# A change to a kernel

A Trainium2 kernel in raw Bass. Each change is traced through the code before it is run; then its result is given, and at the end why.

## The inputs

From the reference program:

~~~python
D_MODEL = 2048
BATCH = 1
SEQ = 256
DEPTH = 2
CHUNK = 64
N_MIXERS = 2
Q_BLOCK = 128
MLA_HEADS = 16
QK_NOPE = 128
QK_ROPE = 64
V_HEAD = 128
Q_LORA = 512
KV_LORA = 512
ROPE_THETA = 10000.0
MLA_QK = QK_NOPE + QK_ROPE
MLA_WIDTH = MLA_HEADS * V_HEAD
MLA_IN = Q_LORA + KV_LORA + QK_ROPE + MLA_WIDTH
ML_HEADS = 8
ML_QK = 128
ML_V = 256
ML_QK_WIDTH = ML_HEADS * ML_QK
ML_WIDTH = ML_HEADS * ML_V
CONV_W = 4
ML_IN = 2 * ML_QK_WIDTH + 2 * ML_WIDTH + 2 * ML_HEADS + ML_WIDTH
ALPHA = (2 * DEPTH) ** 0.25
BETA = (8 * DEPTH) ** -0.25
EPS = 1e-6
DEPTH_2 = 1
HEAD_DIM = 128
N_HEADS_A = D_MODEL // 256
N_KV_A = max(1, N_HEADS_A // 4)
N_HEADS_B = D_MODEL // 256
GRID_W = 64
NA_ROWS = 8
NA_COLS = 16
ROPE_AXIS_DIM = HEAD_DIM // 2
D_FF = -(-(8 * D_MODEL) // (3 * 256)) * 256
NORM_EPS = 1e-6
D_IN = sum(IN_SPLITS)
_drawn_inputs = setup_inputs
def setup_inputs(seed=0):
    out = dict(first_inputs(seed))
    for name, value in second_inputs(seed + 1).items():
        if name != "x":
            out[name + "_2"] = value
    return out
def setup_inputs(seed=0):
    import zlib
    import numpy as np
    out = dict(_drawn_inputs(seed))
    spreads = {}
    factors = {'mla_q_norm': 8.0,
     'mla_kv_norm': 8.0,
     'ml_conv_b': 8.0,
     'ml_head_norm': 8.0,
     'b_ada_2': 3.21,
     'norm1_w_2': 8.0,
     'q_norm_w_2': 8.0,
     'k_norm_w_2': 8.0,
     'nat_rpb_2': 8.0,
     'norm2_w_2': 3.644}
    for name, (base, spread) in spreads.items():
        noise = np.random.default_rng([zlib.crc32(name.encode()), seed]).standard_normal(out[name].shape)
        drawn = base * np.exp(spread * noise) if base else spread * noise
        out[name] = __import__('jax').numpy.asarray(drawn.astype(out[name].dtype))
    for name, factor in factors.items():
        out[name] = (out[name] * factor).astype(out[name].dtype)
    return out
~~~

## The kernel

This version passes the check below. Parts that the changes do not touch are left out, as marked.

~~~python
from contextlib import ExitStack
import concourse.bass as bass
from concourse import mybir
import numpy as np
ALU = mybir.AluOpType
ACT = mybir.ActivationFunctionType
AX_X = mybir.AxisListType.X
F32 = mybir.dt.float32
F32R = mybir.dt.float32r
I32 = mybir.dt.int32
P = 128
SEQ = 256
# ... lines 13 to 16 left out
HALF = 512
# ... lines 18 to 27 left out
GRID_W, NA_COLS, REL_R, REL_C = 64, 16, 6, 31
# ... lines 29 to 62 left out
TURN_PLAN = (
    "c:dve kr@0:act krt@0:act krT@0:act z1@1:act cT@0:split8 qr@1:act qn0@0:act qn1@1:act qrT@0:dve kn0@1:dve "
    "kn1@0:act v0@1:act v1@0:act z0@1:act mo0@1:dve mo1@0:dve "
    "ada1a@1:act x1Ta@1:split5 mlq@0:taps8 x1Tb:split4 mlk@1:taps8 mv0:act gates:dve mv1@1:act mo_0:act mo_1:act mz0:act mz1@0:act "
    "yTa:split8 lo0:dve yTb:split8 lo1@1:dve "
    "biasa:act biasb:act ada1:dve hTa@1:split5 qa:act hTb:split4 kva@1:act qb:act kb:act g1@1:act qaT@1:act kaT@1:act vb@0:act "
# ... lines 69 to 87 left out
LAST_BLOCK = {"c": B_Z, "z1": B_QR, "qr": B_QN, "qn0": B_QN + 4, "qn1": B_KN, "kn0": B_KN + 4, "kn1": B_V,
# ... lines 89 to 98 left out
BANKS_BEFORE = {_name: 4 * _n for _n, _name in enumerate(
    ("cT", "x1Ta", "x1Tb", "yTa", "yTb", "hTa", "hTb", "mTa", "mTb", "h2Ta", "h2Tb"))}
# ... lines 101 to 104 left out
ADA_BESIDE = {"z1": 16, "kv": 12, "z0": 16, "mo0": 16, "mo1": 14, "mlq": 0, "mlk": 4, "mv0": 16, "mv1": 20, "mo_0": 18,
# ... lines 106 to 135 left out
def two_block_kernel(nc, positions, x, xT, pack, const, gate_b, qk_norm, rpbT, mla_w_in, mla_w_qb, mla_w_kvb,
# ... lines 137 to 140 left out
    with ExitStack() as ctx:
# ... lines 142 to 213 left out
        ones = at("ones", 204.5, [P, P])
# ... lines 215 to 260 left out
        ps = ctx.enter_context(nc.psum_tensor("ps", [P, 8 * HALF], F32))
        w_landed = [sem(f"w_landed{i}") for i in range(RING)]
        hi_ready, lo_ready = sem("hi_ready"), sem("lo_ready")
        block_done = sem("block_done")
# ... lines 265 to 303 left out
        def grp(name):
            return GROUP[name] * 4 * HALF
        def T(name, tok, w=COLS):
            g = grp(name) + tok * 2 * HALF
# ... lines 308 to 451 left out
        def _(pool):
# ... lines 453 to 507 left out
            pool.wait_ge(tile_split, SPLIT_BASE["hTa"] + 5)
# ... lines 509 to 517 left out
        def _(act):
# ... lines 519 to 545 left out
            def turn(name):
                act.wait_ge(*complete(name))
                return grp(name)
# ... lines 549 to 565 left out
            def operand_part(names, part, event, gain, shift):
                name = names[part]
                g = grp(name)
# ... lines 569 to 610 left out
            def key_rope_before(b):
                if b == 9:
                    act.wait_ge(*complete("kr"))
                    nc.scalar.copy(krf[:, :], ps[0:ROPE, grp("kr"):grp("kr") + SEQ]).then_inc(freed_sem["act"], 1)
# ... lines 615 to 623 left out
            each_tok("z1", lambda t: z_tok[:, t, COLS:], ACT.Silu)
            g = grp("cT")
# ... lines 626 to 691 left out
            whole("ada1a", mods[:, 0, :], width=16)
# ... lines 693 to 700 left out
            def conv_before(q):
                g = grp(("mlq", "mlk")[q])
# ... lines 703 to 758 left out
            for name, k0, b0, b1 in (("yTa", 0, 3, 8), ("yTb", 8, 8, 16)):
                for k in range(8):
                    if k % 2 == 0:
                        bank_turned(name, k // 2)
                    o = grp(name) + k * SEQ
# ... lines 764 to 791 left out
            operand_part(("hTa", "hTb"), 0, "h_full", *modulated)
            rest_blocks(B_QA, 4, 8)
            operand_part(("hTa", "hTb"), 1, "h_full", *modulated)
# ... lines 795 to 864 left out
            for name in ("mTa", "mTb"):
                g = grp(name)
# ... lines 867 to 891 left out
            def ffn_hi(p):
                act.wait_ge(ev("ffn_turned"), p + 1)
                g = grp(f"ffn{p}")
# ... lines 895 to 928 left out
        def _(dve):
# ... lines 930 to 977 left out
            def turn(name):
                dve.wait_ge(*complete(name))
                return grp(name)
# ... lines 981 to 983 left out
            def rsqrt(n, scale, src, event=None, at=0):
                a, y, t = ra[:, at:at + n], ry[:, at:at + n], rt[:, at:at + n]
                if n == 1:
# ... lines 987 to 990 left out
                    for _i in range(3):
# ... lines 992 to 994 left out
                        if event is not None and _i == 2:
# ... lines 996 to 1004 left out
                for _i in range(3):
# ... lines 1006 to 1008 left out
                    if event is not None and _i == 2:
# ... lines 1010 to 1065 left out
            nc.vector.memset(ones[:, :], 1.0).then_inc(ev("ones"), 1)
# ... lines 1067 to 1122 left out
            rest(B_Z, 16, "z1", [skip] * 9 + [rope_k])
            first3(B_QR)
            g = grp("cT")
# ... lines 1126 to 1171 left out
            def mla_gated(h):
                after(inverse[h])
                dve.wait_ge(A1["summed"], h + 1)
                if h == 0:
                    dve.wait_ge(freed_sem["act"], FREED["z1"][1])
# ... lines 1177 to 1220 left out
            def quarter(name, tok, c, event):
                dve.wait_ge(*event)
                for cc in c:
                    xs = X[:, tok, COLS + cc * HALF:COLS + (cc + 1) * HALF]
                    o = grp(name) + (2 * tok + cc) * HALF
# ... lines 1226 to 1268 left out
            def conv_before(q):
                g = grp(("mlq", "mlk")[q])
# ... lines 1271 to 1392 left out
            def split_y(name, k0):
                for k in range(8):
                    dve.wait_ge(M2["hi"], k0 + (k | 1) + 1)
                    o = grp(name) + k * SEQ
# ... lines 1397 to 1582 left out
            for name in ("mTa", "mTb"):
                g = grp(name)
# ... lines 1585 to 1623 left out
            def ffn_product(p):
                up = gate_up(grp(f"ffn{p}"))[:, :, 1, :]
# ... lines 1626 to 1628 left out
            def ffn_lo(p):
                g = grp(f"ffn{p}")
# ... lines 1631 to 1665 left out
            def last_quarter(c):
                dve.wait_ge(*(complete("down1") if c else (ev("down1_three"), 1)))
                cols_ = slice(COLS + c * HALF, COLS + (c + 1) * HALF)
                o = grp("down1") + (2 + c) * HALF
# ... lines 1670 to 1682 left out
        def _(pe):
            mm = nc.tensor.matmul
            def start(name):
# ... lines 1686 to 1688 left out
                return grp(name)
            def done(ins):
                ins.then_inc(turn_done, 1)
            def token_part(g, n_rows, H, L, b, tok, per_block=1, sub=0, cs=None, row=None):
                k = b * per_block + sub
                xh, xl = (m[:, k if row is None else row, tok * P:(tok + 1) * P] for m in (H, L))
                for x, w, first in ((xh, hi, k == 0), (xh, lo, False), (xl, hi, False)):
                    for c in cs or range(COLS // per_block // HALF):
                        o = g + (2 * tok + c) * HALF
                        c0 = (sub + c) * HALF
                        ins = mm(ps[:, o:o + HALF], x, w[:, b % RING, c0:c0 + HALF], start=first,
                                 stop=(k == n_rows - 1 and x is xl), skip_group_check=True)
                return ins
            def token_major(name, n0, nb, H, L, need=None, width=COLS, per_block=1, blocks=None,
                            then=lambda b: None, half_done=False):
                b0, b1 = blocks or (0, nb)
                g = start(name) if b0 == 0 else grp(name)
                for b in range(b0, b1 - RING if half_done else b1):
                    pe.wait_ge(lo_ready, n0 + b + 1)
                    for sub in range(per_block):
                        if need is not None:
                            pe.wait_ge(*need(b * per_block + sub))
                        for tok in range(TOK):
                            ins = token_part(g, nb * per_block, H, L, b, tok, per_block, sub)
                    ins.then_inc(block_done, 1)
                    then(b)
                if half_done:
                    for b in range(b1 - RING, b1):
                        pe.wait_ge(lo_ready, n0 + b + 1)
                        if need is not None:
                            pe.wait_ge(*need(b))
                        ins = token_part(g, nb, H, L, b, 0)
                    ins.then_inc(ev(name + "_half"), 1)
                    if half_done == "quarters":
                        for b in range(b1 - RING, b1):
                            ins = token_part(g, nb, H, L, b, 1, cs=(0,))
                        ins.then_inc(ev(name + "_three"), 1)
                    for b in range(b1 - RING, b1):
                        token_part(g, nb, H, L, b, 1, cs=(1,) if half_done == "quarters" else None) \
                            .then_inc(block_done, 1)
            def feature_block(g, k, j, H, L, first, last):
                for m in range(8):
                    for w, x, lead in ((hi, H, True), (hi, L, False), (lo, H, False)):
                        o = g + m * SEQ
                        ins = mm(ps[:, o:o + SEQ], w[:, j, m * P:(m + 1) * P], x(k),
                                 start=first and lead and m % 2 == 0, stop=last and w is lo, skip_group_check=True)
                ins.then_inc(block_done, 1)
            def feature_major(name, n0, nb, H, L, need=None, blocks=None):
                b0, b1 = blocks or (0, RING)
                g = start(name) if b0 == 0 else grp(name)
                for b in range(b0, b1):
                    pe.wait_ge(lo_ready, n0 + b + 1)
                    if need is not None:
                        pe.wait_ge(*need(b))
                    feature_block(g, b, b % RING, lambda k: H[:, k, :], lambda k: L[:, k, :], b == 0, b == nb - 1)
                if nb > RING and blocks is None:
                    with pe.Fori(1, nb // RING) as gg:
                        for j in range(RING):
                            pe.wait_ge(lo_ready, RING * gg + (n0 + j + 1))
                            feature_block(g, RING * gg + j, j, lambda k: H[:, bass.ds(k, 1), :].rearrange(flat),
                                          lambda k: L[:, bass.ds(k, 1), :].rearrange(flat), False, True)
            def small_linear(name, n, count):
                g = start(name)
                pe.wait_ge(ev("small_lo"), count)
                for k in range(KD):
                    for w, x in ((small_hi, XH), (small_hi, XL), (small_lo, XH)):
                        ins = mm(ps[0:n, g:g + SEQ], w[:, k, 0:n], x[:, k, :],
                                 start=(k == 0 and w is small_hi and x is XH),
                                 stop=(k == KD - 1 and w is small_lo), skip_group_check=True)
                done(ins)
            def transposes(name, tiles, waits={}):
                g = start(name)
                for n, (o, src) in enumerate(tiles):
                    if n in waits:
                        pe.wait_ge(*waits[n])
                    ins = nc.tensor.transpose(ps[0:src.shape[1], g + o:g + o + P], src, ident[:, :])
                    if name in BANKS_BEFORE and n % 4 == 3:
                        ins.then_inc(tiles_turned, 1)
                if name not in BANKS_BEFORE:
                    done(ins)
            def turn_first(name, src, ready, order):
                g = grp(name)
                ends = order[3::4] if order[0][1] != order[1][1] else order[1::2] if order[0][1] == TOK - 1 else ()
                for k, tok in order:
                    if k == 0:
                        pe.wait_ge(*ready[tok])
                    o = g + k * SEQ + tok * P
                    ins = nc.tensor.transpose(ps[:, o:o + P], src[:, tok, k * P:(k + 1) * P], ident[:, :])
                    if (k, tok) in ends:
                        ins.then_inc(tiles_turned, 1)
            def chunks_ready(name):
                return lambda k: (tile_split, SPLIT_BASE[name] + (k + 1 if k < 2 else k // 2 + 2))
# ... lines 1781 to 1787 stand in the diff
                    small_linear("kr", ROPE, 1)
                if b == 7:
                    g = start("krt")
                    pe.wait_ge(ev("ident"), 16)
                    pe.wait_ge(freed_sem["act"], FREED["kr"][1])
                    for tok in range(TOK):
                        ins = nc.tensor.transpose(ps[:, g + 2 * tok * HALF:g + 2 * tok * HALF + ROPE],
                                                  krf[:, tok * P:(tok + 1) * P], ident[0:ROPE, 0:ROPE])
                    done(ins)
                if b == 13:
                    pe.wait_ge(ev("k_roped"), 1)
                    transposes("krT", [(tok * P, krr_tok[:, tok].rearrange(flat)) for tok in range(TOK)])
            token_major("z1", B_Z, 16, XH, XL, then=key_rope_after)
            transposes("cT", operand_tiles(c_tok, 0))
            token_major("qr", B_QR, 4, CH, CL, lambda k: (tile_split, k + 1))
            for q in range(2):
                feature_major(f"qn{q}", B_QN + 4 * q, 4, CH, CL)
            CHv, CLv = CH[:, 4:8, :], CL[:, 4:8, :]
            pe.wait_ge(ev("q_roped"), 2)
            transposes("qrT", [(k * SEQ + tok * P, qrr_tok[:, tok, 2 * k:2 * k + 2, :].rearrange(flat))
                               for k in range(8) for tok in range(TOK)])
            for q in range(2):
                feature_major(f"kn{q}", B_KN + 4 * q, 4, CHv, CLv, lambda k: (tile_split, k + 5))
            for q in range(2):
                token_major(f"v{q}", B_V + 4 * q, 4, CHv, CLv)
            def mla_scores(h):
                if h:
                    pe.wait_ge(A1["exped"], h)
                else:
                    pe.wait_ge(ev("krT_zero"), 2)
                    pe.wait_ge(freed_sem["act"], FREED["v1"][1])
                hd = mla_head(h)
                for blk, (o, nk) in enumerate(MLA_UNITS):
                    t = slice(blk * P, (blk + 1) * P)
                    dst = ps[:, mla_score + o:mla_score + o + nk]
                    mm(dst, qT[:, hd, t], kT[:, hd, 0:nk], start=(blk == 0), stop=False, skip_group_check=True)
                    ins = mm(dst, qrT[:, hd // 2, t], krT[:, hd % 2, 0:nk], start=False, stop=True,
                             skip_group_check=True)
                ins.then_inc(A1["scored"], 1)
            def mla_turns(h):
                pe.wait_ge(A1["exped"], h + 1)
                if h:
                    pe.wait_ge(A1["copied"], h)
                for n in range(3):
                    ins = nc.tensor.transpose(ps[:, mla_turned + n * P:mla_turned + (n + 1) * P],
                                              prob[:, h % 2, n * P:(n + 1) * P], ident[:, :])
                ins.then_inc(A1["turned"], 1)
            def mla_values(h):
                pe.wait_ge(A1["copied"], h + 1)
                if h:
                    pe.wait_ge(A1["scaled"], h)
                hd = mla_head(h)
                for n, (tok, keys) in enumerate(((0, 0), (1, 0), (1, 1))):
                    o = mla_value + tok * P
                    ins = mm(ps[:, o:o + P], probT[:, n * P:(n + 1) * P], v_tok[:, keys, hd * P:(hd + 1) * P],
                             start=(n == 0), stop=(tok == keys), skip_group_check=True)
                ins.then_inc(A1["summed"], 1)
            def mla_backs(h):
                pe.wait_ge(A1["scaled"], h + 1)
                if h:
                    pe.wait_ge(A1["lo"], h)
                for tok in range(TOK):
                    ins = nc.tensor.transpose(ps[:, mla_back + tok * P:mla_back + (tok + 1) * P],
                                              y_tok[:, (2 * h + tok) % 4, :], ident[:, :])
                ins.then_inc(A1["backed"], 1)
            def mla_step(k, part):
                if part == 0:
                    if 1 <= k < MLA_H + 1:
                        mla_turns(k - 1)
                    if k < MLA_H:
                        mla_scores(k)
                else:
                    if 2 <= k < MLA_H + 2:
                        mla_backs(k - 2)
                    if 1 <= k < MLA_H + 1:
                        mla_values(k - 1)
            def z_part(b, tok):
                if tok == 0:
                    pe.wait_ge(lo_ready, B_Z0 + b + 1)
                ins = token_part(grp("z0"), 16, XH, XL, b, tok)
                if tok:
                    ins.then_inc(block_done, 1)
                elif b == 15:
                    ins.then_inc(ev("z0_half"), 1)
            def out_part(b, tok):
                if tok == 0:
                    pe.wait_ge(lo_ready, B_MO + b + 1)
                    pe.wait_ge(A1["lo"], b + 1)
                if b == 0 and tok == 0:
                    pe.wait_ge(ev("z0_freed0"), 1)
                if b == 0 and tok == 1:
                    pe.wait_ge(freed_sem["act"], FREED["z0"][1])
                ins = token_part(grp("mo0"), 16, YH, YL, b, tok, row=mla_head(b))
                if tok:
                    ins.then_inc(block_done, 1)
            start("z0")
            for slot in range(16):
                if slot < 12:
                    for tok in range(TOK):
                        z_part(slot, tok)
                else:
                    tok, pair = divmod(slot - 12, 2)
                    for b in (12 + 2 * pair, 13 + 2 * pair):
                        z_part(b, tok)
                mla_step(slot // 2, slot % 2)
            for slot in range(16):
                for part in range(2):
                    if slot < RING:
                        out_part(2 * (slot % 2) + part, slot // 2)
                    else:
                        out_part(slot, part)
                    mla_step(8 + slot, part)
            pe.wait_ge(A1["lo"], MLA_H)
            token_major("mo1", B_MO + 16, 16, YH, YL, half_done="quarters")
            def ada_columns(name, vecs, units, between=None):
                g = start(name)
                pe.wait_ge(ada_used, 16 * units)
                for n, vec in enumerate(vecs):
# ... lines 1906 to 1916 stand in the diff
            x1_tiles = chunks_ready("x1Ta")
            feature_major("mlq", B_CONV, 16, XH, XL, x1_tiles, blocks=(0, 5))
            pe.wait_ge(ev("normed0"), 2)
            pe.wait_ge(ev("normed1"), 2)
            transposes("x1Tb", operand_tiles(X, 8))
            feature_major("mlq", B_CONV, 16, XH, XL, x1_tiles, blocks=(5, 16))
            feature_major("mlk", B_CONV + 16, 16, XH, XL)
            token_major("mv0", B_VOZ, 16, XH, XL, then=lambda b: small_linear("gates", 40, 2) if b == 13 else None)
            for n, name in enumerate(("mv1", "mo_0", "mo_1")):
                token_major(name, B_VOZ + 16 * (n + 1), 16, XH, XL)
            def prepare_heads():
                pe.wait_ge(freed_sem["act"], FREED["mo_1"][1])
                pe.wait_ge(ev("exp_m"), 1)
                for n, src in enumerate((gi, gF)):
                    for tok in range(TOK):
                        o = 6 * HALF + 16 * n + 8 * tok
                        ins = nc.tensor.transpose(ps[:, o:o + 8], src[:, tok * P:(tok + 1) * P], ident[0:8, 0:8])
                ins.then_inc(M2["prep"], 1)
                pe.wait_ge(ev("select"), 16)
                pe.wait_ge(ev("qk"), 16)
            def head_scores(h):
                if h >= 1:
                    pe.wait_ge(M2["arg"], h)
                b = 4 * HALF
                mm(ps[:, b:b + SEQ], select[:, h, :], ge[:, :], start=True, stop=True,
                   skip_group_check=True).then_inc(M2["bc"], 1)
                if h >= 1:
                    pe.wait_ge(M2["w"], h)
                b = 5 * HALF
                kk, qq = qkT[:, h, 1, :], qkT[:, h, 0, :]
                mm(ps[:, b:b + SEQ], kk[:, 0:P], qq, start=True, stop=True, skip_group_check=True)
                mm(ps[:, b + SEQ:b + SEQ + P], kk[:, P:SEQ], qq[:, P:SEQ], start=True, stop=True,
                   skip_group_check=True).then_inc(M2["st"], 1)
            def head_values(h):
                pe.wait_ge(M2["w"], h + 1)
                d = decay[:, h % 2, :]
                for tok in range(TOK):
                    if h >= 1:
                        pe.wait_ge(M2["h"], 2 * (h - 1) + tok + 1)
                    else:
                        pe.wait_ge(M2["prepc"], 1)
                    b = (6 + tok) * HALF
                    parts = [(d[:, 0:P], 0)] if tok == 0 else [(d[:, P:SEQ], 0), (d[:, SEQ:SEQ + P], 1)]
                    for n, (w, s) in enumerate(parts):
                        ins = mm(ps[:, b:b + ML_V + 1], w, mv[:, s, h, :], start=(n == 0),
                                 stop=(n == len(parts) - 1), skip_group_check=True)
                    ins.then_inc(M2["pv"], 1)
            def heads_after(b):
                if b == 0:
                    prepare_heads()
                if b % 4 == 0:
                    head_scores(b // 4)
                if b % 4 == 3:
                    head_values(b // 4)
            token_major("mz0", B_VOZ + 64, 16, XH, XL, then=heads_after)
            token_major("mz1", B_VOZ + 80, 16, XH, XL, then=lambda b: heads_after(16 + b))
            pe.wait_ge(M2["w"], ML_H)
            pe.wait_ge(M2["y"], 8)
            transposes("yTa", operand_tiles(oz, 0), {8: (M2["h"], 15), 12: (M2["h"], 16)})
            y_tiles = lambda k: (tile_split, SPLIT_BASE["yTa"] + k + 1)
            token_major("lo0", B_LO, 16, XH, XL, y_tiles, blocks=(0, 6))
            pe.wait_ge(M2["y"], 16)
            transposes("yTb", operand_tiles(oz, 8))
            token_major("lo0", B_LO, 16, XH, XL, y_tiles, blocks=(6, 16))
            token_major("lo1", B_LO + 16, 16, XH, XL, half_done=True)
            def ada_row(name, units):
                g = start(name)
                pe.wait_ge(ada_used, 16 * units)
                for n in range(4):
                    ins = mm(ps[:, g + n * HALF:g + (n + 1) * HALF], ones[:, :], acc_g[:, n * HALF:(n + 1) * HALF],
                             start=True, stop=True, skip_group_check=True)
                done(ins)
            pe.wait_ge(ev("toep_r"), 1)
            pe.wait_ge(ev("rel_parts"), 1)
# ... lines 1991 to 1996 stand in the diff
                             rel_parts[:, :, :].rearrange(flat), start=True, stop=True, skip_group_check=True)
                done(ins)
            h_ready = [(ev("h_norm0"), 1), (ev("h_norm1"), 1)]
            first_token, second_token = ([(k, tok) for k in range(8)] for tok in range(TOK))
            ada_columns("ada1", (1,), 8)
            start("hTa")
            turn_first("hTa", h_norm, h_ready, first_token)
            turn_first("hTa", h_norm, h_ready, second_token)
            h_tiles = chunks_ready("hTa")
            token_major("qa", B_QA, 16, XH, XL, h_tiles, blocks=(0, 5))
            for tok in range(TOK):
                pe.wait_ge(ev(f"h_norm{tok}"), 2)
            transposes("hTb", operand_tiles(h_norm, 8))
            token_major("qa", B_QA, 16, XH, XL, h_tiles, blocks=(5, 16))
            token_major("kva", B_KVA, 8, XH, XL, per_block=2)
            feature_major("qb", B_QB, 16, XH, XL)
            feature_major("kb", B_KB, 16, XH, XL)
            def vb_after(b):
                if b == 6:
                    ada_row("g1", 12)
                if b == 9:
                    pe.wait_ge(ev("qk_roped"), 2)
                    transposes("qaT", [(h * SEQ + tok * P, qa_tok[:, tok, h, :]) for h in range(N_A)
                                       for tok in range(TOK)])
                if b == 11:
                    pe.wait_ge(ev("qk_roped"), 4)
                    transposes("kaT", [(h * SEQ + tok * P, kva_tok[:, tok, h, :]) for h in range(N_KV)
                                       for tok in range(TOK)])
            token_major("vb", B_VB, 16, XH, XL, then=vb_after)
            def blk_step(i):
                if i == 0:
                    pe.wait_ge(freed_sem["act"], FREED["vb"][1])
                if i < 32:
                    h, t = (i % 16) // 2, slice(i % 2 * P, (i % 2 + 1) * P)
                    q, k = (qbT[:, h, t], kbT[:, h, :]) if i < 16 else (qaT[:, h, t], kaT[:, h // (N_A // N_KV), :])
                    if i >= 2:
                        pe.wait_ge(A3["exped"], i - 1)
                    o = score_slot(i)
                    mm(ps[:, o:o + SEQ], q, k, start=True, stop=True, skip_group_check=True).then_inc(A3["scored"], 1)
                if i >= 4 and i % 2 == 0:
                    h = (i - 4) // 2
                    pe.wait_ge(A3["copied"], h + 1)
                    if h >= 1:
                        pe.wait_ge(A3["lo"], h)
                    o = value_slot
                    for t in range(TOK):
                        v = vb_tok[:, t, h * HD:(h + 1) * HD] if h < N_A \
                            else kva_tok[:, t, N_KV + (h - N_A) // (N_A // N_KV), :]
                        ins = mm(ps[:, o:o + SEQ], v, probT2[:, t, :], start=(t == 0), stop=(t == TOK - 1),
                                 skip_group_check=True)
                    ins.then_inc(A3["summed"], 1)
                if 2 <= i < 34:
                    u = i - 2
                    pe.wait_ge(A3["normed"], u + 1)
                    if u >= 2 and u % 2 == 0:
                        pe.wait_ge(A3["copied"], u // 2)
                    for t in range(TOK):
                        o = turn_slot + t * SEQ + u % 2 * P
                        ins = nc.tensor.transpose(ps[:, o:o + P], prob2[:, u % 3, t * P:(t + 1) * P], ident[:, :])
                    ins.then_inc(A3["turned"], 1)
            def gate_slot(slot):
                q, r = divmod(slot, 16)
                name, n0 = ("ga0", "ga1", "gb0")[q], B_MERGE + 16 * q
                g = grp(name)
                if not ((q < 2 and r >= 12) or (q > 0 and r < 4)):
                    pe.wait_ge(lo_ready, n0 + r + 1)
                    for tok in range(TOK):
                        ins = token_part(g, 16, XH, XL, r, tok)
                    ins.then_inc(block_done, 1)
                    return
                base = 12 if r >= 12 else 0
                tok, pair = divmod(r - base, 2)
                for b in (base + 2 * pair, base + 2 * pair + 1):
                    if tok == 0:
                        pe.wait_ge(lo_ready, n0 + b + 1)
                    if b == 0:
                        last = ("ga0", "ga1")[q - 1]
                        if tok == 0:
                            pe.wait_ge(ev(last + "_freed0"), 1)
                        else:
# ... lines 2077 to 2103 left out
            def turn_product(p):
                pe.wait_ge(ev("ffn_product"), p + 1)
                g = grp(f"ffn{p}")
# ... lines 2107 to 2129 left out
def shape_constants():
# ... lines 2131 to 2138 left out
    qc, kc = (np.arange(P) % GRID_W)[:, None], np.arange(GRID_W)[None]
    start = np.clip(qc - NA_COLS // 2, 0, GRID_W - NA_COLS)
    put("window", np.where((kc >= start) & (kc < start + NA_COLS), 0.0, NEG))
# ... lines 2142 to 2189 left out
~~~

## The check

Each version is built for the chip and then run in the instruction-level simulator with its race detector on. The run must end, and the outputs must be finite and agree with the reference within bounds. A version can fail by a data race, a semaphore race, a deadlock, NaN or inf, wrong values, a read of memory that it has not written, or a refusal by the build. The simulator fills memory that was never written with NaN and refuses most reads of bytes that still belong to an earlier tile. The race detector takes semaphore waits and drains, with what follows from them, as order. Queue order serves between TensorE's matmuls and transposes, except in the row-tile case below; on another engine it does not order a compute instruction's write after an earlier compute instruction's read, whatever the distance. It also counts as data races, when nothing orders them, two engines on one PSUM bank and 32-partition quadrant, reads included; two matmuls from different row tiles of one tiling mode into one bank and quadrant; and two Pool instructions in which different Q7 cores both read or both write the same 16 partitions, the cores being counted from each operand's start partition. A wait on an engine's compute instruction covers its earlier compute instructions. Most reads of SBUF or PSUM bytes last written under another tensor's name are refused, padding included.

## Change 1, to the kernel above

~~~diff
--- before.py
+++ after.py
@@ -1781,7 +1781,12 @@
             def operand_tiles(src, k0):
                 return [(k * SEQ + tok * P, src[:, tok, (k0 + k) * P:(k0 + k + 1) * P])
                         for k in range(8) for tok in range(TOK)]
+            def busy(name, n):
+                o = grp(name) + 3 * HALF
+                for _i in range(n):
+                    mm(ps[:, o:o + P], ones[:, :], ones[:, :], start=True, stop=True, skip_group_check=True)
             pe.wait_ge(ev("ones"), 1)
+            busy("z1", 22)
             token_major("c", B_C, 16, XH, XL, lambda k: (ev("x_lo"), k // 4 + 1))
             def key_rope_after(b):
                 if b == 4:
@@ -1906,11 +1911,14 @@
                     if n:
                         between()
                     for k in range(KD):
+                        if k % 4 == 0:
+                            busy(name, 1)
                         o = g + 16 * n + k
                         ins = mm(ps[:, o:o + 1], acc_s[:, vec, k * P:(k + 1) * P], ones[:, 0:1], start=True, stop=True,
                                  skip_group_check=True)
                 done(ins)
             ada_columns("ada1a", (0,), 4)
+            busy("ada1a", 4)
             start("x1Ta")
             x1_ready = [(ev("normed0"), 1), (ev("normed1"), 1)]
             turn_first("x1Ta", X, x1_ready, [(k, t) for k in range(8) for t in range(TOK)])
@@ -1991,6 +1999,8 @@
             for name, kc0, kc1 in (("biasa", 0, 40), ("biasb", 40, GRID_W)):
                 g = start(name)
                 for kc in range(kc0, kc1):
+                    if kc % 8 == 0:
+                        busy("hTa", 1)
                     o = g + (kc - kc0) // 10 * HALF + (kc - kc0) % 10 * N_A * REL_R
                     c0 = GRID_W - 1 - kc
                     ins = mm(ps[:, o:o + N_A * REL_R], toep_r[:, c0:c0 + P],
~~~

### Trace

1. Hunks in order.
 - Hunk 1 adds `busy(name, n)`: n matmuls of `ones` by `ones` into 128 columns at `grp(name) + 3 * HALF`, the fourth bank of the group. It then calls `busy("z1", 22)` before "c".
 - Hunk 2a adds `busy(name, 1)` at every fourth k of `ada_columns`.
 - Hunk 2b adds `busy("ada1a", 4)` after `ada_columns("ada1a", ...)`.
 - Hunk 3 adds `busy("hTa", 1)` in the bias loops where kc % 8 == 0. No semaphore is added.

2. Operands. `ones` is [P, P] at 204.5 and is already a TensorE operand (`ones[:, 0:1]`, and `ones[:, :]` in `ada_row`). The DVE writes it with `memset(ones[:, :], 1.0).then_inc(ev("ones"), 1)`, and `pe.wait_ge(ev("ones"), 1)` stands before the first `busy`. The output is 128 columns starting on a bank boundary, so it stays in one bank. The operands are legal and written.

3. Groups. `GROUP` itself is left out, but the plan gives z1@1, ada1a@1, x1Ta@1, lo1@1 and hTa@1. Names without a mark appear to alternate. A test of that: yTa follows mz1@0, so it would be group 1. Its transposes carry `{8: (M2["h"], 15), 12: (M2["h"], 16)}`; tile 8 begins its third bank and tile 12 its fourth, and `head_values` uses banks 6 and 7. Group 1 fits. So lo0 is 0, yTb 1, lo1 1, biasa 0, biasb 1, ada1 0.

4. `busy("z1", 22)` writes bank 7. Does it disturb "c"? With c in group 0, "c" fills banks 0 to 3. Later z1 opens bank 7 with `start=first` at k = 0, which clears the bits and overwrites. The Trainium skill says matmuls complete in program order, so the z1 data lands last. No printed reader touches bank 7 this early.

5. Hunk 2a for "ada1a": the results go to columns g + k of bank 4, and `busy` goes to bank 7. It follows `start(name)`, whose wait is left out but serves the group. ACT reads `whole("ada1a", mods[:, 0, :], width=16)`, bank 4 only. For "ada1" the pair is banks 0 and 3, again after `start`. Any call in the omitted tail cannot be judged.

6. Hunk 2b: four writes to bank 7 after `done(ins)`. ACT may be reading bank 4 then, a different bank. The x1Ta transposes reach bank 7 later on the same engine. This closes.

7. Hunk 3, by hand. For biasa kc = 0..39, o = g + (kc // 10) * 512 + (kc % 10) * 48. kc = 0 gives bank 0, kc = 20 bank 2, kc = 39 bank 3 at column 432. `busy` runs at kc = 0, 8, 16, 24, 32, in bank 7. For biasb, 24 columns blocks use banks 4 to 6 and `busy` at 40, 48, 56 uses bank 7, so the bias results themselves are untouched.

8. Who holds bank 7 when kc = 0 of biasa is issued? The previous turn in group 1 is lo1, issued as `token_major("lo1", B_LO + 16, 16, XH, XL, half_done=True)`. Its `token_part` writes o = g + (2 * tok + c) * HALF; tok = 1, c = 1 is bank 4 + 3 = 7. These are the last matmuls of lo1, and they must then be read from PSUM for the residual.

9. What orders that read before `busy`? Between them PE has `wait_ge(ev("toep_r"), 1)`, `wait_ge(ev("rel_parts"), 1)` and `start("biasa")`. The first two concern bias operands; their setters are left out. `start("biasa")` serves group 0, whose earlier holder is lo0. The release of lo1 would be awaited by `start("biasb")`, after all forty biasa steps. The `h_norm` waits come later still, in `turn_first("hTa", ...)`.

10. So `busy("hTa", 1)` at kc = 0 writes bank 7 just after the last lo1 matmul, while another engine still has to read lo1's bank 7. That is an unordered write against a read of the same 128 columns, plus two engines on one bank and quadrant. The value damage would be 128.0 in place of the sums, since `start=True` overwrites. If biasa instead sat in group 1, kc = 32 would clobber kc = 30 and 31 in the same bank, so that reading gives no safety either.

11. Weighing: the z1 and ada additions hold on the printed lines. The hunk 3 writes during biasa borrow a bank from a group that PE has not yet been granted. Only an unseen setter of `toep_r` or `rel_parts` placed after the lo1 reads could order them. The forecast is a data race on bank 7 between PE and the reader of lo1.

Verdict before the run: it fails with a data race (chance of passing: 14 in 100).

### Result

The version failed with a data race.

~~~text
PsumBankConflict: PSUM bank conflict (core 0): DVE READ(ps) and the earlier PE WRITE(ps) both use PSUM bank 7, partitions 0-31, and nothing orders them: the earlier instruction is PE instruction #4306 and engine DVE is only synchronized with PE instructions through #4278.
Prior Instruction I-14843 :  PE Matmult out=[dt.float32@ps_set+3584:[[4096, 128], [1, 128]]] in=[dt.float32@ones_118_set:[[128, 128], [1, 128]], dt.float32@ones_118_set:[[128, 128], [1, 128]]] start_tensor_calc=True stop_tensor_calc=True tile_size=(128, 128) tile_position=(0, 0) 
Current Instruction I-7903 : DVE TensorScalarPtr wait:S[block_done]>=268 out=[dt.float32@X_54_set+3072:[[4096, 128], [1, 1024]]] in=[dt.float32@X_54_set+3072:[[4096, 128], [1, 1024]], 1.4142135623730951, dt.float32@ps_set+3072:[[4096, 128], [1, 1024]]] op0=AluOpType.mult reverse0=False op1=AluOpType.add reverse1=False apply_transpose=False is_tensor_scalar_addr=False is_scalar_tensor_tensor=True is_tensor_tensor_scan=False negate_second_output=False  update:S[dve_freed]++1
~~~

## Trying a fix

Step 10 found it: the PE write at `ps_set+3584` is `busy("hTa", 1)`, and the DVE read at `ps_set+3072`, 1024 wide, takes lo1's banks 6 and 7. PE #4306 lies past #4278. Each filler must use columns its own turn overwrites.

~~~diff
--- before.py
+++ after.py
@@ -2000,7 +2000,7 @@
                 g = start(name)
                 for kc in range(kc0, kc1):
+                    o = g + (kc - kc0) // 10 * HALF + (kc - kc0) % 10 * N_A * REL_R
                     if kc % 8 == 0:
-                        busy("hTa", 1)
-                    o = g + (kc - kc0) // 10 * HALF + (kc - kc0) % 10 * N_A * REL_R
+                        mm(ps[:, o:o + P], ones[:, :], ones[:, :], start=True, stop=True, skip_group_check=True)
                     c0 = GRID_W - 1 - kc
                     ins = mm(ps[:, o:o + N_A * REL_R], toep_r[:, c0:c0 + P],
~~~

All eight fillers stay, in banks their bias turn writes anyway. The widest offset is 384, so 128 columns end at 512, inside the bank. Later bias matmuls overwrite every filled column below 480; earlier results keep their data. Columns 480 to 511 hold leftovers, likely unread. The remaining risk is another `busy` call hidden by this report, above all `ada_columns` in the left-out tail. Chance of passing: 82 in 100.

The patched version passed the check.

The pass confirms that the race is gone; the patched version was not run on a chip. The patch cures it: all eight fillers stay, in the group their turn holds, and no bias result is lost. "Each filler must use columns its own turn overwrites" is too strict: columns without live results, in granted banks where no accumulation is open, suffice, and the patch itself leaves columns 480 to 511 at `kc` = 8 and 48. That these are unread rested on left-out readers. No run tested the `z1` and `ada_columns` fillers alone.

## Why change 1 failed

The deciding rule, in the check and on the Trainium skill's PSUM page alike: two engines on one bank and quadrant need order. Before the change, the biasa loop wrote only banks 0 to 3, and PE came back to lo1's banks only after `start("biasb")`. The page measures collisions with wrong read data on trn2. Even without overlap in time, an early write would leave 128.0 in columns that lo1 still needs. On a chip the DVE could add wrong values for lo1.

The trace in hindsight. The forecast was right, and for the real cause. Steps 8 to 10 decided it.

Step 3 inferred the groups because `GROUP` is left out; the message's write offset confirms hTa in group 1, and the DVE read agrees with lo1 there. That biasa is in group 0 follows as well: in group 1 `start("biasa")` would have awaited lo1's release, yet the message shows a filler behind that call unordered with lo1's read. Step 9 rested on unseen setters of `toep_r` and `rel_parts`; the message shows that they do not order the read. That `start("biasb")` awaits lo1's release was inferred; the pass of the patched version, whose biasb fillers and bias results follow that call, is consistent with it.

Step 10's second fault, kc = 32 over kc = 30 and 31, was conditional on biasa sharing hTa's group. The failing version lacks it, and the patched version avoids it because its filler at kc = 32 starts at column 96, past both results.

To carry over. When filler matmuls are added beside a PSUM turn, check that every other engine's use of the banks and quadrants they write is ordered against them. The wait in a turn's `start` gives that order against the readers of the last turn in the group it grants, not for a group whose last result another engine may still be reading. Check too that no result still needed stands in the columns they write, and that their `start=True` does not clear the written-bits of an accumulation still open in the same bank and quadrant.
